# A change to a kernel

A Trainium2 kernel in Tile. Each change is traced through the code before it is run; then its result is given, and at the end why.

## The reference

~~~python
import jax, jax.numpy as jnp
from jax import lax
import numpy as np
D_MODEL = 1024
BATCH = 1
SEQ = 2048
DEPTH = 1
CHUNK = 64
HEAD_DIM = 64
N_HEADS_SB = 4
N_HEADS_CH = 8
CONV_CH = 256
CONV_WIDTH = 3
N_PREV_CHUNKS = 8
BAND = (N_PREV_CHUNKS + 1) * CHUNK
REL_CLIP = 128
Q_BLOCK = 128
D_SB = N_HEADS_SB * HEAD_DIM
D_CH = N_HEADS_CH * HEAD_DIM
D_MIX = D_SB + D_CH + CONV_CH
D_IN = 3 * D_SB + 3 * D_CH + 3 * CONV_CH
N_OUT_GROUPS = D_MIX // HEAD_DIM
D_FF = ((8 * D_MODEL // 3 + 255) // 256) * 256
EPS = 1e-6
kernel_name = "hybrid_stickbreak_chunkattn_shortconv_block"
def rmsnorm(x, w):
    xf = x.astype(jnp.float32)
    y = xf * lax.rsqrt(jnp.mean(xf * xf, axis=-1, keepdims=True) + EPS)
    return (y * w.astype(jnp.float32)).astype(x.dtype)
def group_rmsnorm(y, w):
    b, s, _ = y.shape
    yg = y.astype(jnp.float32).reshape(b, s, N_OUT_GROUPS, HEAD_DIM)
    yg = yg * lax.rsqrt(jnp.mean(yg * yg, axis=-1, keepdims=True) + EPS)
    return (yg.reshape(b, s, D_MIX) * w.astype(jnp.float32)).astype(y.dtype)
def to_heads(t):
    b, s, _ = t.shape
    return t.reshape(b, s, -1, HEAD_DIM).transpose(0, 2, 1, 3)
def from_heads(t):
    b, h, s, d = t.shape
    return t.transpose(0, 2, 1, 3).reshape(b, s, h * d)
def stick_breaking_attention(q, k, v):
    b, h, s, d = q.shape
    n = s // Q_BLOCK
    qb = (q.astype(jnp.float32) * (d ** -0.5)).reshape(b, h, n, Q_BLOCK, d)
    kb = k.astype(jnp.float32).reshape(b, h, n, Q_BLOCK, d)
    vb = v.astype(jnp.float32).reshape(b, h, n, Q_BLOCK, d)
    idx = jnp.arange(Q_BLOCK)
    after_mat = (idx[:, None] > idx[None, :]).astype(jnp.float32)
    diag_mask = idx[None, :] < idx[:, None]
    out = jnp.zeros((b, h, n, Q_BLOCK, d), jnp.float32)
    carry = jnp.zeros((b, h, n, Q_BLOCK), jnp.float32)
    for o in range(n):
        z = jnp.einsum('bhnqd,bhnkd->bhnqk', qb[:, :, o:], kb[:, :, :n - o])
        log_rest = jax.nn.log_sigmoid(-z)
        if o == 0:
            log_rest = jnp.where(diag_mask, log_rest, 0.0)
        after = jnp.einsum('bhnqj,js->bhnqs', log_rest, after_mat) + carry[:, :, o:, :, None]
        w = jnp.exp(jax.nn.log_sigmoid(z) + after)
        if o == 0:
            w = jnp.where(diag_mask, w, 0.0)
        out = out.at[:, :, o:].add(jnp.einsum('bhnqk,bhnkd->bhnqd', w, vb[:, :, :n - o]))
        carry = carry.at[:, :, o:].add(jnp.sum(log_rest, axis=-1))
    return out.reshape(b, h, s, d).astype(v.dtype)
def chunked_relpos_attention(q, k, v, rel_bias):
    b, h, s, d = q.shape
    nc = s // CHUNK
    pad = N_PREV_CHUNKS * CHUNK
    qc = (q.astype(jnp.float32) * (d ** -0.5)).reshape(b, h, nc, CHUNK, d)
    kpad = jnp.pad(k, ((0, 0), (0, 0), (pad, 0), (0, 0))).reshape(b, h, nc + N_PREV_CHUNKS, CHUNK, d)
    vpad = jnp.pad(v, ((0, 0), (0, 0), (pad, 0), (0, 0))).reshape(b, h, nc + N_PREV_CHUNKS, CHUNK, d)
    band_idx = jnp.arange(nc)[:, None] + jnp.arange(N_PREV_CHUNKS + 1)[None, :]
    kb = kpad[:, :, band_idx].reshape(b, h, nc, BAND, d).astype(jnp.float32)
    vb = vpad[:, :, band_idx].reshape(b, h, nc, BAND, d).astype(jnp.float32)
    scores = jnp.einsum('bhcqd,bhckd->bhcqk', qc, kb)
    p = jnp.arange(CHUNK)[:, None]
    m = jnp.arange(BAND)[None, :]
    rel = jnp.clip(N_PREV_CHUNKS * CHUNK + p - m, -REL_CLIP, REL_CLIP) + REL_CLIP
    bias = rel_bias.astype(jnp.float32)[:, rel]
    valid = jnp.repeat(band_idx >= N_PREV_CHUNKS, CHUNK, axis=1)
    scores = jnp.where(valid[None, None, :, None, :], scores + bias[None, :, None], -jnp.inf)
    probs = jax.nn.softmax(scores, axis=-1)
    out = jnp.einsum('bhcqk,bhckd->bhcqd', probs, vb)
    return out.reshape(b, h, s, d).astype(v.dtype)
def short_conv_mixer(gate_b, gate_c, xc, conv_w):
    hc = gate_c * xc
    y = lax.conv_general_dilated(
        hc, conv_w[:, None, :].astype(hc.dtype), window_strides=(1,),
        padding=[(CONV_WIDTH - 1, 0)], dimension_numbers=('NWC', 'WIO', 'NWC'),
        feature_group_count=CONV_CH)
    return gate_b * y
def swiglu(x, w_gate, w_up, w_down):
    return (jax.nn.silu(x @ w_gate) * (x @ w_up)) @ w_down
def setup_inputs(seed: int = 0) -> dict:
    key = jax.random.key(seed)
    ks = jax.random.split(key, 14)
    f32 = jnp.float32
    def gain(k, n):
        return 1.0 + 0.02 * jax.random.normal(k, (DEPTH, n), f32)
    return {
        "x": jax.random.normal(ks[0], (BATCH, SEQ, D_MODEL), f32),
        "attn_norm_w": gain(ks[1], D_MODEL),
        "w_in": jax.random.normal(ks[2], (DEPTH, D_MODEL, D_IN), f32) * D_MODEL ** -0.5,
        "q_norm_w": gain(ks[3], HEAD_DIM),
        "k_norm_w": gain(ks[4], HEAD_DIM),
        "rel_bias": 0.1 * jax.random.normal(ks[5], (DEPTH, N_HEADS_CH, 2 * REL_CLIP + 1), f32),
        "conv_w": jax.random.normal(ks[6], (DEPTH, CONV_WIDTH, CONV_CH), f32) * CONV_WIDTH ** -0.5,
        "out_norm_w": gain(ks[7], D_MIX),
        "w_out": jax.random.normal(ks[8], (DEPTH, D_MIX, D_MODEL), f32) * D_MIX ** -0.5,
        "ffn_norm_w": gain(ks[9], D_MODEL),
        "w_gate": jax.random.normal(ks[10], (DEPTH, D_MODEL, D_FF), f32) * D_MODEL ** -0.5,
        "w_up": jax.random.normal(ks[11], (DEPTH, D_MODEL, D_FF), f32) * D_MODEL ** -0.5,
        "w_down": jax.random.normal(ks[12], (DEPTH, D_FF, D_MODEL), f32) * D_FF ** -0.5,
    }
def reference(x, attn_norm_w, w_in, q_norm_w, k_norm_w, rel_bias, conv_w, out_norm_w,
              w_out, ffn_norm_w, w_gate, w_up, w_down):
    widths = [D_SB] * 3 + [D_CH] * 3 + [CONV_CH] * 3
    split_points = [int(v) for v in np.cumsum(widths)[:-1]]
    for l in range(DEPTH):
        h = rmsnorm(x, attn_norm_w[l])
        proj = h @ w_in[l]
        (q_a, k_a, v_a, q_b, k_b, v_b, g_b, g_c, x_c) = jnp.split(proj, split_points, axis=-1)
        y_sb = from_heads(stick_breaking_attention(to_heads(q_a), to_heads(k_a), to_heads(v_a)))
        qh = rmsnorm(to_heads(q_b), q_norm_w[l])
        kh = rmsnorm(to_heads(k_b), k_norm_w[l])
        y_ch = from_heads(chunked_relpos_attention(qh, kh, to_heads(v_b), rel_bias[l]))
        y_cv = short_conv_mixer(g_b, g_c, x_c, conv_w[l])
        y = group_rmsnorm(jnp.concatenate([y_sb, y_ch, y_cv], axis=-1), out_norm_w[l])
        x = x + y @ w_out[l]
        x = x + swiglu(rmsnorm(x, ffn_norm_w[l]), w_gate[l], w_up[l], w_down[l])
    return x
_drawn_inputs = setup_inputs
def setup_inputs(seed=0):
    import zlib
    import numpy as np
    out = dict(_drawn_inputs(seed))
    spreads = {}
    factors = {'q_norm_w': 4.525,
     'k_norm_w': 5.723,
     'out_norm_w': 3.726,
     'ffn_norm_w': 5.106,
     'rel_bias': 3.528}
    for name, (base, spread) in spreads.items():
        noise = np.random.default_rng([zlib.crc32(name.encode()), seed]).standard_normal(out[name].shape)
        drawn = base * np.exp(spread * noise) if base else spread * noise
        out[name] = __import__('jax').numpy.asarray(drawn.astype(out[name].dtype))
    for name, factor in factors.items():
        out[name] = (out[name] * factor).astype(out[name].dtype)
    return out
~~~

## The kernel

This version passes the check below. Parts that the changes do not touch are left out, as marked.

~~~python
from contextlib import ExitStack
from itertools import chain, islice
import concourse.bass as bass
import concourse.tile as tile
from concourse import mybir
from concourse._compat import with_exitstack
from concourse.masks import make_identity
F32 = mybir.dt.float32
F32R = mybir.dt.float32r
F16 = mybir.dt.float16
BF16 = mybir.dt.bfloat16
I32 = mybir.dt.int32
# ... lines 13 to 15 left out
D = 1024
KT = D // 128
HD = 64
EPS = 1e-6
NEG = -1e30
NEVER = -1e37
WSC = float(2 ** 14)
DOWN = float(2 ** -15)
GRP = 512
CW = 640
def run_all(steps):
    for _ in steps:
        pass
# ... lines 29 to 31 left out
def trunk(ctx: ExitStack, tc: tile.TileContext, x, anw, w_in, qnw, knw, biasx, conv_w, onw, w_out,
          fnw, w_gate, w_up, w_down, out):
    nc = tc.nc
    NTOK = x.shape[0]
    NB = NTOK // 128
# ... lines 37 to 40 left out
    HT = NTOK // 2
# ... lines 42 to 45 left out
    consts = ctx.enter_context(tc.tile_pool(name="consts", bufs=1))
    hp = ctx.enter_context(tc.tile_pool(name="hp", bufs=1))
    wp = ctx.enter_context(tc.tile_pool(name="wp", bufs=8))
    xp = ctx.enter_context(tc.tile_pool(name="xp", bufs=6))
    sp = ctx.enter_context(tc.tile_pool(name="sp", bufs=4))
    dp = ctx.enter_context(tc.tile_pool(name="dp", bufs=1, space=bass.MemoryType.DRAM))
    ps = ctx.enter_context(tc.tile_pool(name="ps", bufs=1, space=bass.MemoryType.PSUM))
    ident = consts.tile([128, 128], F32, name="ident")
# ... lines 54 to 66 left out
    qks = consts.tile([128, 3], F32, name="qks")
    halo = consts.tile([128, 2, 2], F32, name="halo")
    nc.vector.memset(halo, 0.0)
# ... lines 70 to 81 stand in the diff
        y = small(n, name + "y")
        t = small(n, name + "t")
        nc.vector.tensor_scalar(y.bitcast(I32), a.bitcast(I32), 1, None, op0=ALU.logical_shift_right)
        nc.vector.tensor_scalar(y.bitcast(I32), y.bitcast(I32), -1.0,
                                float(0x5F3759DF + 2 ** 30 - 2 ** 22), op0=ALU.mult, op1=ALU.add)
        for i in range(3):
            if n == 1:
                nc.vector.tensor_scalar(t, y, y, a, op0=ALU.mult, op1=ALU.mult)
            else:
                nc.vector.tensor_tensor(t, y, y, ALU.mult)
                nc.vector.tensor_tensor(t, t, a, ALU.mult)
            if i < 2:
                nc.vector.scalar_tensor_tensor(y, t, 1.5, y, op0=ALU.add, op1=ALU.mult)
            else:
                nc.vector.scalar_tensor_tensor(t, t, 0.5, y, op0=ALU.add, op1=ALU.mult)
                nc.vector.tensor_tensor(y, y, t, ALU.add)
        return y
# ... lines 99 to 105 left out
    def block(key):
        def cols(w, k, c, n):
# ... lines 108 to 119 left out
        ks = [slice(4 * i, 4 * i + 4) for i in range(2)]
# ... lines 121 to 127 left out
    wd = {}
    DS = {}
    INV = {}
    def descale(key, i):
        ds, one = DS[key]
        return ds[:, 0:1] if one else ds[:, i:i + 1]
# ... lines 134 to 162 stand in the diff
                    w = wp.tile([128, 2, D], F16, name="w16", tag="w16")
                    nc.sync.dma_start(w, t)
                    made.append(w)
# ... lines 166 to 180 stand in the diff
                                    op0=ALU.logical_shift_right)
            nc.vector.tensor_scalar(sc[:, :c].bitcast(I32), t[:, :c].bitcast(I32), -1.0, 204.0,
                                    op0=ALU.mult, op1=ALU.add)
            nc.vector.tensor_scalar(sc[:, :c].bitcast(I32), sc[:, :c].bitcast(I32), 23, None,
                                    op0=ALU.logical_shift_left)
# ... lines 186 to 216 stand in the diff
    def load_down(f, low):
        raw = wp.tile([128, D], F32, name="wr", tag="wr", bufs=4)
        nc.sync.dma_start(raw, w_down[f * 128:(f + 1) * 128, :])
        hi = wp.tile([128, D], F32R, name="wh", tag="w16")
        nc.scalar.copy(hi, raw)
        lo = wp.tile([128, D], F32R, name="wl", tag="w16")
        low.tensor_tensor(lo, raw, f32(hi), ALU.subtract)
        return hi, lo
    def hcols(g):
        return hp.tile([128, KT, GRP], F16, name=f"hh{g % len(HALVES[0])}"), \
            hp.tile([128, KT, GRP], F16, name=f"hl{g % len(HALVES[0])}")
# ... lines 228 to 242 stand in the diff
        gt = xp.tile([128, D], F32, name="gain", tag="gain", bufs=1)
        nc.sync.dma_start(gt, bass.AP(tensor=w.tensor, offset=w.offset, ap=[[0, 128], [1, D]]))
        if key not in GS:
            gs = consts.tile([128, 2], F32, name=f"gs{key}")
            m = small(1, "gm")
            nc.vector.tensor_reduce(m, gt, axis=AX.X, op=ALU.max, apply_absolute_value=True)
            nc.vector.tensor_scalar(m, m, 1e-30, None, op0=ALU.max)
            t = gs[:, 0:1].bitcast(I32)
            nc.vector.tensor_scalar(t, m.bitcast(I32), 23, None, op0=ALU.logical_shift_right)
            nc.vector.tensor_scalar(t, t, -1.0, float(2 * 127 + 9), op0=ALU.mult, op1=ALU.add)
            nc.vector.tensor_scalar(t, t, 23, None, op0=ALU.logical_shift_left)
            nc.vector.reciprocal(gs[:, 1:2], gs[:, 0:1])
            GS[key] = gs
            INV[key] = gs[:, 1:2]
        nc.vector.tensor_scalar(gt, gt, GS[key][:, 0:1], None, op0=ALU.mult)
# ... lines 258 to 272 stand in the diff
            nc.tensor.matmul(o, sh(k), ml(k), start=False, stop=False)
            nc.tensor.matmul(o, sl(k), mh(k), start=False, stop=(k == n - 1))
            yield cost
    VS = {}
    ZS = {}
# ... lines 278 to 283 left out
    def late_consts():
# ... lines 285 to 303 left out
        nc.vector.reciprocal(qks[:, 1:2], qks[:, 0:1])
        nc.vector.tensor_scalar(qks[:, 2:3], qks[:, 1:2], -1.0, None, op0=ALU.mult)
# ... lines 306 to 323 stand in the diff
                yield from self.ahead()
        def beside(self, steps):
            more = iter(()) if self.patient else self.ahead()
            self.patient = False
            for i, c in enumerate(steps):
                yield c
# ... lines 330 to 361 stand in the diff
            for t in range(0, 4, 2):
# ... lines 363 to 376 stand in the diff
        nc.scalar.activation(st[:, 0, :], src, AF.Copy, scale=scale)
        nc.vector.scalar_tensor_tensor(st[:, 1, :], src, scale, st[:, 0, :], op0=ALU.mult, op1=ALU.subtract)
        for part in range(2):
            nc.sync.dma_start(d[pair, half, part][:, c:c + GRP], st[:, part, :])
    def v_block(H, groups, W, c0, head0, prep=None):
# ... lines 382 to 387 left out
        def use(g, t, o):
            st = ap.tile([128, 2, 4, 2, HD], F16, name="vst", tag="vst")
            ov = o.rearrange("p (n d) -> p n d", d=HD)
            sv = st.rearrange("p b h a d -> p (b h) a d")
            nc.scalar.activation(sv[:, :, 0, :], ov, AF.Copy, scale=DOWN)
            nc.vector.scalar_tensor_tensor(sv[:, :, 1, :], ov, DOWN, sv[:, :, 0, :],
                                           op0=ALU.mult, op1=ALU.subtract)
            hf, c = where(g)
            b = c // 128 + t
            nc.sync.dma_start(vd[head0, hf][:, b:b + 2], st)
        yield from proj_N(H, groups, units, use, prep)
    def stick_qk(H, groups, W, pair):
        key = ("qk", pair)
        u = W.get(key)
        if pair not in ZS:
            zs = consts.tile([128, 2], F32, name=f"zs{pair}")
# ... lines 404 to 410 left out
    def chunk_qk(H, groups, W, pair):
# ... lines 412 to 414 left out
        def use(g, t, o):
# ... lines 416 to 425 left out
            if t == 2:
                nc.vector.tensor_scalar(a, a, -0.5 / HD, -0.5 * EPS, op0=ALU.mult, op1=ALU.add)
                r = rsqrt(a, 16, "qr")
                for b in (0, 2):
                    sv = qk[b].rearrange("p (n d) -> p n d", d=HD)
                    rb = r[:, 4 * b:4 * b + 8, None]
                    nc.gpsimd.tensor_tensor(sv, sv, rb.to_broadcast([128, 8, HD]), ALU.mult)
# ... lines 433 to 443 stand in the diff
        GB = {}
        def use_gc(g, o):
            gc = ap.tile([128, 520], F32, name="gc", tag="w2")
            nc.scalar.activation(gc[:, :512], o, AF.Copy, scale=descale(("cx", b), 0))
            HC[g] = gc
        def use_xc(g, o):
# ... lines 450 to 458 left out
            nc.vector.scalar_tensor_tensor(t1[:, :512], hc[:, 2:514], cw[:, b, 0:1], t1[:, :512],
                                           op0=ALU.mult, op1=ALU.add)
            GB[g] = t1
        def use_gb(g, o):
            t1 = GB[g]
            nc.vector.scalar_tensor_tensor(t1[:, :512], o, descale(("cb", b), 0), t1[:, :512],
# ... lines 465 to 493 stand in the diff
        n = len(vs)
        def high(i):
            nc.tensor.matmul(av, wh[:, i * 128:(i + 1) * 128], vs[i], start=first and i == 0,
                             stop=last and i == n - 1 > 0)
        high(0)
        for i, v in enumerate(vs):
            nc.tensor.matmul(av[:, :HD], wl[:, i * 128:(i + 1) * 128], v[:, 0, :], start=False,
                             stop=last and n == 1)
# ... lines 502 to 551 stand in the diff
            yield piece(b, n)
            b += n
# ... lines 554 to 585 stand in the diff
        more = 0 if half == 0 else (HT if stick else 512)
        K = ap.tile([128, HT + more], F16, name="k", tag="k")
        V = ap.tile([128, (HT + more) // 128, 2, HD], F16, name="v", tag="v")
        rows = slice(head % 2 * 64, head % 2 * 64 + 64)
        for j in range(2):
            at = slice(j * 64, j * 64 + 64)
# ... lines 592 to 603 left out
        for g in groups:
# ... lines 605 to 607 left out
            for j in range(2):
                src = qd[head // 2, half, j][rows, c:c + GRP]
                for i, q in enumerate((q1, q2)):
                    at = (i + j) % 2 * 64
                    nc.sync.dma_start(q[at:at + 64, :], src)
            for t in range(3, -1, -1):
                T = g * 4 + t
                cols = slice(t * 128, (t + 1) * 128)
                if stick:
# ... lines 617 to 625 stand in the diff
            nc.scalar.activation(sq, yt[:, i * 512:(i + 1) * 512], AF.Square)
            nc.vector.reduce_sum(a[:, 8 * i:8 * i + 8], sq.rearrange("p (n d) -> p n d", d=HD), axis=AX.X)
        nc.vector.tensor_scalar(a, a, -0.5 / HD, -0.5 * EPS, op0=ALU.mult, op1=ALU.add)
        r = rsqrt(a, 16, "yr")
        yv = yt.rearrange("p (n d) -> p n d", d=HD)
        nc.vector.tensor_tensor(yv, yv, r[:, :, None].to_broadcast([128, 16, HD]), ALU.mult)
# ... lines 632 to 644 stand in the diff
                cc = slice(cb * 256, (cb + 1) * 256)
                units = W.get(("o", cb))
                def use(g, t, o):
                    xs = xp.tile([128, 2, 256], F32, name="xs", tag="xs", bufs=2)
                    T = g * 4 + t
                    nc.sync.dma_start(xs, x[T * 128:T * 128 + 256, cc].rearrange("(b p) c -> p b c", p=128))
                    nc.vector.scalar_tensor_tensor(xs, o.rearrange("p (b c) -> p b c", b=2),
                                                   descale(("o", cb), 0), xs, op0=ALU.mult, op1=ALU.add)
                    for b in range(2):
                        nc.sync.dma_start(x1d[T + b][:, cc], xs[:, b, :])
                yield from proj_N(H, [g], units, use, prep if cb == 0 else None)
# ... lines 656 to 669 stand in the diff
    waiting = []
    clock = [0.0]
    done = set()
    def later(after, what):
        waiting.append((clock[0] + after, what))
        waiting.sort(key=lambda w: w[0])
    def fill():
        H = [{}, {}, {}]
        W = stream
        rows = [x_rows(H[0], HALVES[0]), x_rows(H[1], HALVES[1]), y_rows(H[2], HALVES[0])]
        for half, groups in enumerate(HALVES):
# ... lines 681 to 700 left out
    HALF = [("v", C_VA), ("qk", 0), ("qk", 1), ("cx", 0), ("cb", 0), ("v", C_VB), ("cqk", 0), ("cqk", 1),
            ("v", C_VB + 256), ("cqk", 2), ("cqk", 3), ("cx", 1), ("cb", 1)]
    OUT = [("o", cb) for cb in range(4)]
    FFN = [("gu", f) for f in range(NF)]
# ... lines 705 to 715 stand in the diff
        start = 3.6 * ng + 4 * unit
        whole = 3.6 * ng + 24 * unit
        src = fill()
        def run(upto):
            while clock[0] < upto:
                c = next(src, None)
                if c is None:
                    while waiting:
                        waiting.pop(0)[1]()
                    return False
                clock[0] += c
                while waiting and waiting[0][0] <= clock[0]:
                    waiting.pop(0)[1]()
            return True
        def count(half):
            bl = [NB - 4 * g - t for g in HALVES[half] for t in range(4)]
# ... lines 732 to 752 stand in the diff
            for head in range(12):
                need = (half, head // 2 if head < 4 else 2 + (head - 4) // 2)
                while need not in done:
                    run(clock[0] + 0.5)
                for p in attend(half, groups, head):
                    if origin is None:
# ... lines 759 to 781 stand in the diff
        X1 = {}
        H = HF[half]
        def product(u, g):
            steps = hidden(u, H[g])
# ... lines 786 to 790 left out
        def silu(f, o):
            sg = fp.tile([128, GRP], F32, name="sg", tag="sg", bufs=3)
# ... lines 793 to 801 left out
        def down(fs, G, W):
            for g in groups:
                for t in range(4):
# ... lines 805 to 811 stand in the diff
                            st, en = i == 0, i == len(fs) - 1
                            nc.tensor.matmul(o, gh[:, cs], wh[:, cc], start=st, stop=False)
                            nc.tensor.matmul(o, gh[:, cs], wl[:, cc], start=False, stop=False)
                            nc.tensor.matmul(o, gl[:, cs], wh[:, cc], start=False, stop=en)
# ... lines 816 to 820 left out
        ygain = []
        for fs in sets:
            G = {f: {} for f in fs}
            if half == 0 and prev is not None and blocks:
# ... lines 825 to 831 stand in the diff
                for g in groups:
                    run_all(frows[half].need(g, 2))
# ... lines 834 to 851 left out
        for g in groups:
            for t in range(4):
                T = g * 4 + t
                nc.sync.dma_start(out[T * 128:(T + 1) * 128, :], X1[T])
    ffn(0, HALVES[0])
    groups = HALVES[1]
    H = {}
    run_all(out_proj(H, groups, stream, y_rows(H, groups), frows[1]))
    ffn(1, groups)
def kernel(**inputs):
# ... lines 862 to 866 left out
    args = [nc.dram_tensor(n, a.shape, mybir.dt.from_np(a.dtype), kind="ExternalInput").ap()
            for n, a in arrays.items()]
    shape = arrays["in_x"].shape
    args.append(nc.dram_tensor("out_0", shape, F32, kind="ExternalOutput").ap())
# ... lines 871 to 886 left out
~~~

## The check

Each version is built for the chip and then run in the instruction-level simulator with its race detector on. The run must end, and the outputs must be finite and agree with the reference within bounds. A version can fail by a data race, a semaphore race, a deadlock, NaN or inf, wrong values, a read of memory that it has not written, or a refusal by the build. The simulator fills memory that was never written with NaN and refuses most reads of bytes that still belong to an earlier tile. Tile gives a tile its slot at its first write; tiles of one tag take their slots in the order in which the code first writes them, while other ready work may be reordered; a deadlock over slots is found when the kernel is built. The race detector takes semaphore waits and drains, with what follows from them, as order. Queue order serves between TensorE's matmuls and transposes, except in the row-tile case below; on another engine it does not order a compute instruction's write after an earlier compute instruction's read, whatever the distance. It also counts as data races, when nothing orders them, two engines on one PSUM bank and 32-partition quadrant, reads included; two matmuls from different row tiles of one tiling mode into one bank and quadrant; and two Pool instructions in which different Q7 cores both read or both write the same 16 partitions, the cores being counted from each operand's start partition. A wait on an engine's compute instruction covers its earlier compute instructions. Most reads of SBUF or PSUM bytes last written under another tensor's name are refused, padding included.

## Change 1, to the kernel above

~~~diff
--- before.py
+++ after.py
@@ -70,12 +70,45 @@
     ydr = [dp.tile([128, D], F32, name=f"ydr{t}") for t in range(NB)]
     x1d = [dp.tile([128, D], F32, name=f"x1d{t}") for t in range(NB)]
     ynd = [dp.tile([128, D], F32, name=f"ynd{t}") for t in range(NB)]
+    class Bank:
+        rings = {}
+        def __init__(self):
+            self.done = False
+            self.piece = running[0]
+            self.force = None
+        def read(self, what):
+            def once():
+                if not self.done:
+                    self.done = True
+                    what()
+            self.force = once
+            return once
+    running = [None]
+    def bank(name, bufs, cols=512):
+        ring = Bank.rings.setdefault(name, [])
+        if len(ring) == bufs:
+            old = ring.pop(0)
+            while not old.done:
+                old.force() if old.force is not None else advance(old.piece)
+        ring.append(Bank())
+        return ps.tile([128, cols], F32, name=name, tag=name, bufs=bufs), ring[-1]
     def acc():
-        return ps.tile([128, 512], F32, name="acc", tag="acc", bufs=2)
+        return bank("acc", 2)
     def sc1():
-        return ps.tile([128, 512], F32, name="sc", tag="sc", bufs=3)
+        return bank("sc", 3)
     def tpb():
-        return ps.tile([128, 512], F32, name="tp", tag="tp", bufs=2)
+        return bank("tp", 2)
+    def advance(p):
+        before, running[0] = running[0], p
+        wait = next(p[1], "over")
+        running[0] = before
+        if wait == "over":
+            line.remove(p)
+            traced[p[2]] -= 1
+        else:
+            p[0] = wait or 1
+    line = []
+    traced = [None, None]
     def small(n, name, dt=F32):
         return sp.tile([128, n], dt, name=name, tag=f"{name}{n}", bufs=4)
     def rsqrt(a, n, name):
@@ -134,29 +167,25 @@
     class Weights:
         def __init__(self, plan):
             self.plan = plan
-            self.raw, self.ready = {}, {}
+            self.raw, self.ready, self.steps = {}, {}, {}
             self.at = 0
+            self.paced = True
         def load(self, n):
-            if n >= len(self.plan) or n in self.raw or self.plan[n] in wd:
+            if n >= len(self.plan) or n in self.raw or n in self.ready or self.plan[n] in wd:
                 return
-            key = self.plan[n]
-            shape, one, gain, srcs = block(key)
-            ss = small(2, "ws", BF16)
+            shape, one, gain, srcs = block(self.plan[n])
             tiles = []
-            for i, unit in enumerate(srcs):
+            for unit in srcs:
                 raw = wp.tile([128, D], F32, name="wr", tag="wr", bufs=4)
                 rv = raw.rearrange(f"p ({shape[0]}) -> p {shape[0]}", **shape[1])
                 for put, src in unit:
                     nc.sync.dma_start(put(rv), src)
-                with nc.allow_low_precision(reason="a bound, to a factor of two"):
-                    nc.scalar.activation(junk(), raw, AF.Square, accum_out=ss[:, i:i + 1])
                 tiles.append(raw)
-            self.raw[n] = ss, tiles
+            self.raw[n] = tiles
         def split(self, n):
             if n >= len(self.plan) or n in self.ready:
                 return
             key = self.plan[n]
-            shape, one, gain, srcs = block(key)
             if key in wd and n not in self.raw:
                 made = []
                 for t in wd[key]:
@@ -166,15 +195,22 @@
                 self.ready[n] = made
                 return
             self.load(n)
-            ss, tiles = self.raw.pop(n)
+            shape, one, gain, srcs = block(key)
+            tiles = self.raw.pop(n)
+            self.ready[n] = made = []
             m = len(tiles)
-            o = tpb()
+            c = 1 if one else m
+            ss = small(2, "ws", BF16)
+            for i, raw in enumerate(tiles):
+                with nc.allow_low_precision(reason="a bound, to a factor of two"):
+                    nc.scalar.activation(junk(), raw, AF.Square, accum_out=ss[:, i:i + 1])
+            yield 3.0
+            o, bk = tpb()
             if one:
                 for i in range(m):
                     nc.tensor.matmul(o[:, 0:1], ones, ss[:, i:i + 1], start=i == 0, stop=i == m - 1)
             else:
                 nc.tensor.matmul(o[:, 0:m], ones, ss[:, 0:m], start=True, stop=True)
-            c = 1 if one else m
             t = small(2, "wt")
             sc = small(2, "wsc")
             nc.vector.tensor_scalar(t[:, :c].bitcast(I32), o[:, :c].bitcast(I32), 24, None,
@@ -186,31 +222,37 @@
             ds = consts.tile([128, 2], F32, name=f"ds{len(DS)}")
             nc.vector.reciprocal(ds[:, :c], sc[:, :c])
             nc.vector.tensor_scalar(ds[:, :c], ds[:, :c], INV[gain], None, op0=ALU.mult)
+            bk.done = True
             DS[key] = ds, one
-            made = []
+            wd[key] = [dp.tile([128, 2, D], F16, name=f"wd{len(wd)}_{i}") for i in range(m)]
             for i, raw in enumerate(tiles):
+                yield 1.5
                 w = wp.tile([128, 2, D], F16, name="w16", tag="w16")
                 nc.scalar.activation(raw, raw, AF.Copy, scale=sc[:, 0:1] if one else sc[:, i:i + 1])
                 nc.scalar.copy(w[:, 0, :], raw)
                 nc.gpsimd.tensor_tensor(w[:, 1, :], raw, w[:, 0, :], ALU.subtract)
+                nc.sync.dma_start(wd[key][i], w)
                 made.append(w)
-            wd[key] = [dp.tile([128, 2, D], F16, name=f"wd{len(wd)}_{i}") for i in range(m)]
-            for w, t in zip(made, wd[key]):
-                nc.sync.dma_start(t, w)
-            self.ready[n] = made
-        def ahead(self):
-            self.split(self.at)
-            self.load(self.at + 1)
+        def start(self, n, after=0.0):
+            self.steps[n] = self.split(n)
+            if self.paced:
+                later(after, lambda: self.more(n))
+            else:
+                run_all(self.steps[n])
+        def more(self, n):
+            after = next(self.steps[n], None)
+            if after is not None:
+                later(after, lambda: self.more(n))
         def get(self, key):
             n = self.at
             assert self.plan[n] == key, (key, self.plan[n])
             self.at += 1
-            self.split(n)
+            if n not in self.steps:
+                self.steps[n] = self.split(n)
+            run_all(self.steps[n])
             self.load(n + 1)
-            if n:
-                self.ahead()
-            else:
-                later(6.0, self.ahead)
+            self.start(n + 1, 2.0)
+            self.load(n + 2)
             shape = SH_T if block(key)[0] is SH_T else SH_N
             v = f"p ({shape[0]}) -> p {shape[0]}"
             return [tuple(w[:, j, :].rearrange(v, **shape[1]) for j in range(2)) for w in self.ready.pop(n)]
@@ -228,15 +270,17 @@
     def to_T(xn, hh, hl, t):
         cs = slice(t * 128, (t + 1) * 128)
         for i in range(2):
-            p = sc1()
+            p, bk = sc1()
             ks = slice(4 * i, 4 * i + 4)
             for k in range(4):
                 c = (4 * i + k) * 128
                 nc.tensor.transpose(p[:, k * 128:(k + 1) * 128], xn[:, c:c + 128], ident)
-            pk = p.rearrange("p (k c) -> p k c", k=4)
-            nc.scalar.copy(hh[:, ks, cs], pk)
-            nc.vector.tensor_tensor(hl[:, ks, cs], pk, hh[:, ks, cs], ALU.subtract)
+            def parts(pk=p.rearrange("p (k c) -> p k c", k=4), ks=ks):
+                nc.scalar.copy(hh[:, ks, cs], pk)
+                nc.vector.tensor_tensor(hl[:, ks, cs], pk, hh[:, ks, cs], ALU.subtract)
+            parts = bk.read(parts)
             yield 0.45
+            parts()
     GS = {}
     def gain_row(key):
         w = {"a": anw, "o": onw, "f": fnw}[key]
@@ -258,15 +302,16 @@
         return gt
     def junk():
         return xp.tile([128, D], BF16, name="junk", tag="junk", bufs=1)
-    def rms_rows(xt, gain, xo=None):
-        xo = xt if xo is None else xo
-        ss = small(1, "ss")
-        nc.scalar.activation(junk(), xt, AF.Square, accum_out=ss)
-        a = small(1, "sa")
-        nc.vector.tensor_scalar(a, ss, -0.5 / D, -0.5 * EPS, op0=ALU.mult, op1=ALU.add)
-        r = rsqrt(a, 1, "rr")
-        nc.vector.scalar_tensor_tensor(xo, xt, r, gain, op0=ALU.mult, op1=ALU.mult)
-        return xo
+    def rms_rows(tiles, gain):
+        a = small(2, "sa")
+        for i, xt in enumerate(tiles):
+            nc.scalar.activation(junk(), xt, AF.Square, accum_out=a[:, i:i + 1])
+        yield 0.0
+        nc.vector.tensor_scalar(a, a, -0.5 / D, -0.5 * EPS, op0=ALU.mult, op1=ALU.add)
+        r = rsqrt(a, 2, "rr")
+        for i, xt in enumerate(tiles):
+            nc.vector.scalar_tensor_tensor(xt, xt, r[:, i:i + 1], gain, op0=ALU.mult, op1=ALU.mult)
+        yield 0.0
     def mm3(o, sh, sl, mh, ml, n, cost=0.65):
         for k in range(n):
             nc.tensor.matmul(o, sh(k), mh(k), start=(k == 0), stop=False)
@@ -306,18 +351,29 @@
         for b in range(2):
             nc.sync.dma_start(cw[:, b, :], conv_w[:, b * 128:(b + 1) * 128].rearrange("t p -> p t"))
     class Rows:
-        def __init__(self, H, groups, make):
-            self.H, self.make = H, make
+        def __init__(self, H, groups, fetch, norm=None):
+            self.H, self.fetch, self.norm = H, fetch, norm
             self.todo = [(g, t) for g in groups for t in (0, 2)]
             self.made = set()
+            self.got = {}
             self.patient = False
+        def get(self, g, t):
+            if (g, t) not in self.got:
+                self.got[g, t] = [self.fetch(g, b) for b in (t, t + 1)]
+            return self.got[g, t]
         def ahead(self):
             if self.todo:
                 g, t = self.todo.pop(0)
                 if t == 0:
                     self.H[g] = hcols(g)
-                for b in (t, t + 1):
-                    yield from to_T(self.make(g, b), *self.H[g], b)
+                tiles = self.get(g, t)
+                if t == 0:
+                    self.get(g, 2)
+                if self.norm is not None:
+                    yield from self.norm(tiles)
+                for b, xt in zip((t, t + 1), tiles):
+                    yield from to_T(xt, *self.H[g], b)
+                del self.got[g, t]
                 self.made.add((g, t))
         def need(self, g, t):
             while (g, t) not in self.made:
@@ -330,32 +386,41 @@
                 if i % 4 == 3:
                     yield from islice(more, 1)
             yield from more
+    def normed(key):
+        gain = []
+        def norm(tiles):
+            if not gain:
+                gain.append(gain_row(key))
+            yield from rms_rows(tiles, gain[0])
+        return norm
     def x_rows(H, groups):
-        gain = []
-        def make(g, b):
+        def fetch(g, b):
             xt = xp.tile([128, D], F32, name="xt", tag="xt")
             r0 = g * GRP + b * 128
             nc.sync.dma_start(xt, x[r0:r0 + 128, :])
-            if not gain:
-                gain.append(gain_row("a"))
-            return rms_rows(xt, gain[0])
-        return Rows(H, groups, make)
+            return xt
+        return Rows(H, groups, fetch, normed("a"))
     def y_rows(H, groups):
-        def make(g, b):
+        def fetch(g, b):
             yt = xp.tile([128, D], F32, name="yt", tag="xt")
             nc.sync.dma_start(yt, ynd[g * 4 + b])
             return yt
-        return Rows(H, groups, make)
+        return Rows(H, groups, fetch)
+    def behind(what):
+        if stream.paced:
+            later(0.8, what)
+        else:
+            what()
     def proj_T(H, groups, u, use, between=None):
         wh, wl = u
         for g in groups:
             hh, hl = H[g]
             if between is not None and g == groups[-1]:
                 yield from between()
-            o = acc()
+            o, bk = acc()
             yield from mm3(o, lambda k: wh[:, k, :], lambda k: wl[:, k, :], lambda k: hh[:, k, :],
                            lambda k: hl[:, k, :], KT)
-            use(g, o)
+            behind(bk.read(lambda g=g, o=o: use(g, o)))
     def proj_N(H, groups, units, use, prep=None):
         for g in groups:
             hh, hl = H.get(g, (None, None))
@@ -363,14 +428,14 @@
                 if prep is not None:
                     yield from prep.need(g, t)
                     hh, hl = H[g]
-                o = acc()
+                o, bk = acc()
                 steps = chain.from_iterable(
                     mm3(o[:, s * 256:(s + 1) * 256], lambda k, cs=cs: hh[:, k, cs],
                         lambda k, cs=cs: hl[:, k, cs], lambda k: units[k // 4][0][:, k % 4],
                         lambda k: units[k // 4][1][:, k % 4], KT, 0.33)
                     for s, cs in ((s, slice((t + s) * 128, (t + s + 1) * 128)) for s in range(2)))
                 yield from prep.beside(steps) if prep is not None else steps
-                use(g, t, o)
+                behind(bk.read(lambda g=g, t=t, o=o: use(g, t, o)))
     def put_parts(src, pair, g, d, scale):
         half, c = where(g)
         st = ap.tile([128, 2, 520], F16, name="st", tag="w2")[:, :, :GRP]
@@ -433,11 +498,12 @@
                 for w in range(2):
                     later(9.0 + 4.0 * w, lambda w=w, both=dict(qk): finish(g, w, both))
         def finish(g, w, both):
-            tp = tpb()
+            tp, bk = tpb()
             for b in range(4):
                 src = both[b // 2 * 2][:, (b % 2) * 256 + w * 128:(b % 2) * 256 + w * 128 + 128]
                 nc.tensor.transpose(tp[:, b * 128:(b + 1) * 128], src, ident)
             put_parts(tp, 2 + pair, g, (qd, kd)[w], nw[:, w:w + 1])
+            bk.done = True
         yield from proj_N(H, groups, units, use)
     def conv_block(H, groups, W, b, between=None):
         HC = {}
@@ -465,29 +531,36 @@
                                            op0=ALU.mult, op1=ALU.mult)
             later(3.0, lambda: finish(g, t1))
         def finish(g, t1):
-            tp = tpb()
+            tp, bk = tpb()
             for i in range(4):
                 nc.tensor.transpose(tp[:, i * 128:(i + 1) * 128], t1[:, i * 128:(i + 1) * 128], ident)
             yc = ap.tile([128, 520], F32, name="yc", tag="w2")
             nc.scalar.copy(yc[:, :512], tp)
+            bk.done = True
             for i in range(4):
                 nc.sync.dma_start(ydr[g * 4 + i][:, 768 + 128 * b:896 + 128 * b], yc[:, i * 128:(i + 1) * 128])
         u = W.get(("cx", b))
         yield from proj_T(H, groups, u[0], use_gc)
         yield from proj_T(H, groups, u[1], use_xc)
         yield from proj_T(H, groups, W.get(("cb", b))[0], use_gb, between)
-    def transposed(src, n):
+    def turned(src, n):
         wh = ap.tile([128, CW], F16, name="wth", tag="wth")
         wl = ap.tile([128, CW], F16, name="wtl", tag="wtl")
-        for b0, b1 in ([(0, 3), (3, 5)] if n == 5 else [(0, n)]):
-            tp = tpb()
+        parts = [(0, 3), (3, 5)] if n == 5 else [(0, n)]
+        tps = []
+        for b0, b1 in parts:
+            tps.append(tpb())
+            for b in range(b0, b1):
+                nc.tensor.transpose(tps[-1][0][:, (b - b0) * 128:(b - b0 + 1) * 128],
+                                    src[:, b * 128:(b + 1) * 128], ident)
+        yield
+        for (tp, bk), (b0, b1) in zip(tps, parts):
+            nc.scalar.activation(wh[:, b0 * 128:b1 * 128], tp[:, :(b1 - b0) * 128], AF.Copy, scale=WSC)
+        yield
+        for (tp, bk), (b0, b1) in zip(tps, parts):
+            bk.done = True
             s = slice(b0 * 128, b1 * 128)
-            c = slice(0, (b1 - b0) * 128)
-            for b in range(b0, b1):
-                nc.tensor.transpose(tp[:, (b - b0) * 128:(b - b0 + 1) * 128],
-                                    src[:, b * 128:(b + 1) * 128], ident)
-            nc.scalar.activation(wh[:, s], tp[:, c], AF.Copy, scale=WSC)
-            nc.vector.scalar_tensor_tensor(wl[:, s], tp[:, c], WSC, wh[:, s], op0=ALU.mult,
+            nc.vector.scalar_tensor_tensor(wl[:, s], tp[:, :(b1 - b0) * 128], WSC, wh[:, s], op0=ALU.mult,
                                            op1=ALU.subtract)
         return wh, wl
     def weighted(av, wh, wl, vs, first, last):
@@ -502,50 +575,55 @@
         for i in range(1, n):
             high(i)
     def put_y(T, head, av, f):
+        av, bk = av
+        yield
+        bk.done = True
         u = ap.tile([128, 2 * HD], F32, name="yu", tag="yu")
         nc.scalar.activation(u, av, AF.Copy, scale=f)
+        yield
         nc.gpsimd.tensor_tensor(u[:, :HD], u[:, :HD], u[:, HD:], ALU.add)
         nc.sync.dma_start(ydr[T][:, head * HD:(head + 1) * HD], u[:, :HD])
     def scores(Q, cols, K, k0, n, diagonal=False):
         q1, q2 = Q
-        z = sc1()
+        z, bk = sc1()
         kc = K[:, k0:k0 + n]
         nc.tensor.matmul(z[:, :n], q1[:, cols], kc, start=True, stop=False)
         if diagonal:
             nc.tensor.matmul(z[:, :128], identb, never, start=False, stop=False)
         nc.tensor.matmul(z[:, :n], q2[:, cols], kc, start=False, stop=True)
-        return z[:, :n]
+        return z[:, :n], bk
     def open_av():
-        return ps.tile([128, 2 * HD], F32, name="av", tag="av", bufs=1)
+        return bank("av", 1, 2 * HD)
     def stick_tile(T, head, K, k0, Q, V, cols):
         state = {}
         def piece(b, n):
             N = n * 128
-            r = {}
-            def front():
-                z = scores(Q, cols, K, (b - k0) * 128, N, b == T)
+            def steps():
+                z, bk = scores(Q, cols, K, (b - k0) * 128, N, b == T)
+                yield
+                bk.done = True
                 be = ap.tile([128, CW], F32, name="be", tag="be")
                 if b == T:
                     state["re"] = ap.tile([128, NB * 128 + 8], F32, name="re", tag="re")
                     nc.gpsimd.memset(state["re"][:, 0:1], 1.0)
                 e = state["re"][:, (b - T) * 128:(b - T) * 128 + N + 1]
                 re = e[:, 1:N + 1]
-                r["w"] = be
+                nc.scalar.activation(re, z, AF.Sigmoid, scale=ZS[head // 2][:, 1:2])
                 nc.scalar.activation(be[:, :N], z, AF.Sigmoid, scale=ZS[head // 2][:, 0:1])
-                nc.scalar.activation(re, z, AF.Sigmoid, scale=ZS[head // 2][:, 1:2])
+                yield
                 nc.vector.tensor_tensor_scan(re, re, zero.to_broadcast([128, N]),
                                              1.0 if b == T else e[:, 0:1], ALU.mult, ALU.add)
                 MUL.tensor_tensor(be[:, 0:N], be[:, 0:N], e[:, 0:N], ALU.mult)
-            def mid():
-                r["T"] = transposed(r["w"], n)
-            def back():
+                yield 5
+                w = yield from turned(be, n)
+                yield 5
                 if b == T:
                     state["av"] = open_av()
                 av = state["av"]
-                weighted(av, *r["T"], [V[:, b + i - k0] for i in range(n)], b == T, b + n == NB)
+                weighted(av[0], *w, [V[:, b + i - k0] for i in range(n)], b == T, b + n == NB)
                 if b + n == NB:
-                    put_y(T, head, av, VS[head])
-            return front, mid, back, n
+                    yield from put_y(T, head, av, VS[head])
+            return steps(), n
         b = T
         while b < NB:
             n = min(4, NB - b)
@@ -554,32 +632,34 @@
     def chunk_tile(T, head, K, k0, Q, V, cols, bias):
         n = min(5, NB - T)
         c0 = (T - k0) * 128
-        r = {}
-        def front():
+        def steps():
             s = ap.tile([128, CW], F32, name="s", tag="be")
             parts = [(0, 320), (320, 320)] if n == 5 else [(0, n * 128)]
             m = small(2, "m")
-            for i, (a, w) in enumerate(parts):
-                z = scores(Q, cols, K, c0 + a, w)
+            zs = [scores(Q, cols, K, c0 + a, w) for a, w in parts]
+            yield
+            for i, ((z, bk), (a, w)) in enumerate(zip(zs, parts)):
+                bk.done = True
                 nc.vector.tensor_tensor_reduce(s[:, a:a + w], z, bias[:, a:a + w], 1.0, NEG, ALU.add,
                                                ALU.max, m[:, i:i + 1])
             nm = small(1, "nm")
             other = m[:, 1:2] if len(parts) == 2 else m[:, 0:1]
             nc.vector.tensor_scalar(nm, m[:, 0:1], other, qks[:, 2:3], op0=ALU.max, op1=ALU.mult)
+            yield
             tot = small(1, "tot")
             nc.scalar.activation(s[:, :n * 128], s[:, :n * 128], AF.Exp, bias=nm, scale=qks[:, 1:2],
                                  accum_out=tot)
+            yield 2
             f = small(1, "f")
             nc.vector.reciprocal(f, tot)
             nc.vector.tensor_tensor(f, f, VS[head], ALU.mult)
-            r["s"], r["f"] = s, f
-        def mid():
-            r["T"] = transposed(r["s"], n)
-        def back():
+            yield 3
+            w = yield from turned(s, n)
+            yield 5
             av = open_av()
-            weighted(av, *r["T"], [V[:, T + b - k0] for b in range(n)], True, True)
-            put_y(T, head, av, r["f"])
-        yield front, mid, back, n
+            weighted(av[0], *w, [V[:, T + b - k0] for b in range(n)], True, True)
+            yield from put_y(T, head, av, f)
+        yield steps(), n
     def attend(half, groups, head):
         k0 = min(groups) * 4
         stick = head < 4
@@ -617,9 +697,11 @@
                     yield from stick_tile(T, head, K, k0, (q1, q2), V, cols)
                 else:
                     yield from chunk_tile(T, head, K, k0, (q1, q2), V, cols, bias)
-    def y_norm(T, gain, tmp):
+    def y_fetch(T):
         yt = xp.tile([128, D], F32, name="yt", tag="xt")
         nc.sync.dma_start(yt, ydr[T])
+        return yt
+    def y_norm(T, yt, gain, tmp):
         a = small(16, "ya")
         for i in range(2):
             sq = tmp()[:, :512]
@@ -632,13 +714,15 @@
         nc.gpsimd.tensor_tensor(yt, yt, gain, ALU.mult)
         nc.sync.dma_start(ynd[T], yt)
     def y_norms(half):
-        assert traced[half], half
+        assert traced[half] == 0, (half, traced)
         groups = HALVES[half]
         gain = gain_row("o")
         for i, g in enumerate(groups):
             for t in range(4):
-                later(6.0 * (4 * i + t), lambda T=g * 4 + t: y_norm(
-                    T, gain, lambda: ap.tile([128, 520], F32, name="ysq", tag="w2")))
+                def start(T=g * 4 + t):
+                    yt = y_fetch(T)
+                    later(5.0, lambda: y_norm(T, yt, gain, lambda: ap.tile([128, 520], F32, name="ysq", tag="w2")))
+                later(6.0 * (4 * i + t), start)
     def out_proj(H, groups, W, prep, rows):
         for g in groups:
             for cb in range(4):
@@ -656,14 +740,11 @@
                 if g == groups[-1] and cb in (1, 2) and len(groups) > 1:
                     yield from rows.ahead()
     def ffn_rows(H, groups):
-        gain = []
-        def make(g, b):
+        def fetch(g, b):
             xt = xp.tile([128, D], F32, name="xf", tag="xt")
             last_row[where(g)[0]] = nc.sync.dma_start(xt, x1d[g * 4 + b])
-            if not gain:
-                gain.append(gain_row("f"))
-            return rms_rows(xt, gain[0])
-        return Rows(H, groups, make)
+            return xt
+        return Rows(H, groups, fetch, normed("f"))
     HF = [{}, {}]
     last_row = [None, None]
     frows = [ffn_rows(HF[i], groups) for i, groups in enumerate(HALVES)]
@@ -705,11 +786,11 @@
     stream = Weights(HALF * 2 + OUT * len(HALVES[0]) + FFN + OUT * len(HALVES[1]) + FFN)
     def hidden(u, h):
         (wh, wl), (hh, hl) = u, h
-        o = acc()
+        o, bk = acc()
+        bk.done = True
         yield from mm3(o, lambda k: wh[:, k, :], lambda k: wl[:, k, :], lambda k: hh[:, k, :],
                        lambda k: hl[:, k, :], KT)
         return o
-    traced = [False, False]
     def weave():
         ng = len(HALVES[0])
         unit = 5.2 * ng
@@ -732,21 +813,21 @@
             return (4 * sum((b + 3) // 4 for b in bl) + 8 * len(bl),
                     4 * sum(bl) + 8 * sum(min(5, b) for b in bl))
         ends = [whole + start + 8.0, 2 * whole + 11.6 * unit / 1.4]
-        line = []
-        LAG1, LAG2 = 3, 5
         BLK = 0.5
-        def stage(i, gap):
-            for j, lag in ((1, LAG1), (2, LAG2), (0, 0)):
-                if 0 <= i - lag < len(line) and line[i - lag] is not None:
-                    line[i - lag][j]()
-                    if j == 2:
-                        line[i - lag] = None
-                        traced[0] = traced[0] or i - lag == first_half - 1
-                run(clock[0] + gap / 3)
-        i = 0
-        first_half = count(0)[0]
+        def beat(gap):
+            for p in list(line):
+                p[0] -= 1
+                if p[0] == 0:
+                    advance(p)
+            run(clock[0] + gap / 3)
+        def stage(p, half, gap):
+            beat(gap)
+            beat(gap)
+            line.append([1, p, half])
+            beat(gap)
         for half, groups in enumerate(HALVES):
             pieces, blocks = count(half)
+            traced[half] = pieces
             origin = None
             spent = 0.0
             at = 0
@@ -759,23 +840,19 @@
                         origin = clock[0]
                         step = (ends[half] - origin + BLK * blocks) / pieces
                     at += 1
-                    spent += BLK * p[3]
-                    gap = max(0.0, origin + at * step - spent - clock[0])
-                    line.append(p)
-                    stage(i, gap)
-                    i += 1
-        for _ in range(LAG2):
-            stage(i, 1.0)
-            i += 1
-        traced[1] = True
+                    spent += BLK * p[1]
+                    stage(p[0], half, max(0.0, origin + at * step - spent - clock[0]))
+        while line:
+            beat(1.0)
         run(1e9)
+        stream.paced = False
     with tc.tile_pool(name="ap", bufs=1) as ap0:
         class _Pool:
             BUFS = dict(k=2, q=4, be=5, re=2, w2=8, wth=3, wtl=3, v=2, vst=1, yu=2, bias=2)
             def tile(self, shape, dt, name, tag):
                 return ap0.tile(shape, dt, name=name, tag=tag, bufs=self.BUFS[tag])
         ap = _Pool()
-        with tc.manual_schedule(engines={mybir.EngineType.PE}):
+        with tc.manual_schedule(engines={mybir.EngineType.PE, mybir.EngineType.DVE, mybir.EngineType.Activation}):
             weave()
     fp = ctx.enter_context(tc.tile_pool(name="fp", bufs=1))
     def ffn(half, groups):
@@ -805,7 +882,8 @@
                     cs = slice(t * 128, (t + 1) * 128)
                     for c in range(2):
                         cc = slice(c * 512, (c + 1) * 512)
-                        o = sc1()
+                        o, bk = sc1()
+                        bk.done = True
                         for i, f in enumerate(fs):
                             gh, gl = G[f][g]
                             wh, wl = W[f]
@@ -825,7 +903,7 @@
                 T = blocks.pop(0)
                 if not ygain:
                     ygain.append(gain_row("o"))
-                y_norm(T, ygain[0], lambda: fp.tile([128, GRP], F32, name="ysq", tag="sg", bufs=3))
+                y_norm(T, y_fetch(T), ygain[0], lambda: fp.tile([128, GRP], F32, name="ysq", tag="sg", bufs=3))
             if prev is None:
                 u, v = [stream.get(("gu", f)) for f in fs]
                 gate = {}
~~~

### Trace

1. Hunks in order.
 - `Bank`/`bank`/`advance`: rings over the PSUM tags acc (2), sc (3), tp (2); pieces kept in `line`.
 - `Weights`: `split` becomes a generator; tags wr (4), w16 (8), `wd`, `ws2`.
 - `to_T`: evacuation goes into `parts`, behind a yield.
 - `rms_rows`: two tiles at once, tag `sa2`. `Rows`: fetch and norm separated, prefetch of (g,2), tag xt (6).
 - `behind`: projection evacuations 0.8 later.
 - `turned`, `put_y`, `stick_tile`, `chunk_tile`: step generators; `finish`, `scores` take a bank; be, wth, wtl, av.
 - `y_norm` split into fetch and norm; `traced` becomes a counter.
 - `beat`/`stage` replace the lags.
 - Manual schedule now also covers DVE and Activation. `hidden` and `down` mark their banks done at once.

2. PSUM space. Tags acc 2, sc 3, tp 2, av 1 give 8 tiles of one bank each (av is `[128, 128]`, padded to a bank). That equals the 8 banks which the Trainium skill's PSUM page gives, and is unchanged.

3. Can a PSUM slot be taken in program order before its old reader is traced, which in-order ACT and DVE would turn into a cycle? `bank` pops the oldest when `len(ring) == bufs` and loops `while not old.done`, calling `force` or `advance(old.piece)`. For acc, `bk.read(...)` is set after mm3 and before the next `acc()`, so the third acc finds a force. For sc in `to_T`, `parts = bk.read(parts)` stands before the yield. For sc and tp in a piece, `running[0]` is the piece, set by `advance`. In `split` and both `finish` functions no yield lies between `tpb()` and `bk.done = True`. Reads are therefore traced before reuse.

4. Re-entry: could `advance` enter a generator already running? `turned` with n = 5 takes two of the two tp slots: ring [A,B] becomes [B,P1], then [P1,P2], so P never pops its own. The forced steps (copy, subtract, `bk.done`) open no bank. `once` sets `self.done` before `what()`, so no evacuation runs twice. Scores for n = 5 take two of three sc slots; no self-pop.

5. Beats for consecutive pieces. A piece is appended with count 1 and runs scores at beat 0. Stick: sigmoids 1, scan 2, transposes 7, high copy 8, low copy 9, weighted 14, `put_y` activation 15, end 16. Chunk: scores 0, reduce 1, exp 2, reciprocal 4, transposes 7, then the same 8, 9, 14, 15, 16. The next piece is three beats behind, so its `open_av` comes at 17, after 15.
 - wth/wtl: written at 8, last read at 14; pieces write at 8, 11, 14, 17. The fourth needs the first, read at 14: three slots serve.
 - be: 1 to 7, about three live of five.
 - `f1` (4 slots): written at 4, 7, 10, 13, 16, the first read at 15: it fits by one beat. A forced sc step can bring the fifth to 15, but `for p in list(line)` runs the older piece first.

6. av in a stick tile: `open_av` is called by the first piece, so `Bank.piece` is that piece, while `put_y` runs in the last. If another tile called `open_av` with the bank undone, `advance` would reach a finished generator and `line.remove(p)` would raise. The next piece would have to gain three beats on a tile's last piece: one from a forced sc and two from a forced tp. For stick pieces, one bank each, that takes three other sc allocations and two tp allocations, each set between two beats. Only the first chunk piece after head 3, with n = 5, gets there more easily. Possible in principle, not shown by the lines.

7. Could forced steps finish a piece that `beat` then touches? The forced ends are the sc, tp and av `done` lines, each followed by another yield, `yield` after the activation in `put_y` included. A forced piece stays in `line`.

8. `traced[half] = pieces`. `count` gives 4·Σ⌈b/4⌉ + 8·len; `stick_tile` yields ⌈(NB−T)/4⌉ pieces for four heads, `chunk_tile` one for eight. Each ends in exactly one decrement, so zero is reached. It now comes at beat 16, about a third of a stage after the old five. Where `y_norms` is called is in lines left out, so the margin of the assert cannot be read.

9. Weights. `get(n)` drains split n, loads n+1, starts n+1 after 2.0, loads n+2. Raw tiles held: two of n+1 and two of n+2 in four wr slots; those of n were read by its split. Pending `more(n)` calls after a drain get None from an exhausted generator. `ready[n]` and `wd[key]` are filled early, but the only one to take the tiles out of `ready`, `get`, does so after `run_all`. A same-key re-read from `wd` comes at least four plan entries later (OUT), after the drained split has traced its stores. `INV[gain]` is set in `gain_row`, for `"a"` and `"f"` called in the first `norm` before its first yield, which matches the old first `make`.

10. `rms_rows`: `a` is `[128, 2]`; both columns are written by `accum_out` before the tensor_scalar. `rsqrt(a, 2, ...)` takes the tensor_tensor branch, the one used with 16. `r[:, i:i + 1]` is a legal per-partition scalar. Values are the same formula.

11. Prefetch of DRAM rows: is `x1d` or `ynd` read before its writer is traced? `frows.ahead` runs at cb 1 and 2 of the last group and reads the first group, whose final `use` is 0.8 late while cb 0 alone takes over 5 per pair. Closed for x1d. `y_rows` reads blocks 2 and 3 of the same group earlier; y_norm blocks are 6 apart plus 5, after about whole + 3.6·ng + 9·unit, while the out-projection starts near 2·whole. With ng = 2 that is some 150 units of slack against 47.

12. Live xt tiles: two current, two prefetched, one from `y_fetch` (5 long, 6 apart): five of six. The gain tag (1 slot) keeps its old creation order.

13. `behind` delays `put_parts` by 0.8, and `attend` loads K and V once `need in done`. The lines adding to `done` are left out. The cqk `finish` already runs at 9 and 13 through `later`, so some delay must exist there; whether it covers 0.8 more cannot be read. For `waiting`, items of equal time keep their order under the stable sort.

14. End of `weave`: `while line: beat(1.0)`, then `run(1e9)` flushes `waiting`, then `paced = False`. Later `acc()` and `sc1()` calls find only done banks, and `hidden`/`down` mark theirs. By then the manual schedule has been left.

15. Weighing. No printed line gives a certain fault. Open are the `done` timing (an unwritten DRAM read, G), the `traced` assert (H) and the av owner (H). In-order ACT and DVE make slot cycles the main class of risk; the forced reads in `bank` close it for PSUM and the beat counts close it for wth, be and `f1`. The riskiest access is the reuse of av, closed by `put_y`'s `bk.done = True` one beat after `weighted`. The forecast is a pass, with moderate confidence.

Verdict before the run: it passes the check (chance of passing: 63 in 100).

### Result

The version produced NaN or inf.

~~~text
NonfiniteError: x1d10_125 has 32768 nan elements, 25%
~~~

## Trying a fix

Tile `x1d10` holds 128 × 1024 = 131072 elements, so 32768, 25%, is one block of 256 columns. In `out_proj`, `use` reads `cc` and `cb` from the enclosing loop. The change queues it by `behind(bk.read(...))`, 0.8 later. After the last pair, t = 2, the loop rebinds both before that call, so rows g*4+2 and g*4+3 go to the next block with its descale. In the last group `rows.ahead` yields after cb 1 and 2 and lets those calls run in time, but cb 0 lands in block 1: block 0 stays unwritten. T = 10 fits if `HALVES[0]` likely ends with group 2. A repair must fix both names when `use` is defined; flushing would lose the delay. The other printed callbacks bind their loop variables or run under per-call names.

~~~diff
--- before.py
+++ after.py
@@ -729,5 +729,5 @@
                 cc = slice(cb * 256, (cb + 1) * 256)
                 units = W.get(("o", cb))
-                def use(g, t, o):
+                def use(g, t, o, cb=cb, cc=cc):
                     xs = xp.tile([128, 2, 256], F32, name="xs", tag="xs", bufs=2)
                     T = g * 4 + t
~~~

Each delayed `use` now keeps its own columns and scale, so all four blocks of rows 8 to 15 are written once, before `run(1e9)` ends and the feed-forward part reads the last group. No tile, slot or yield is added. Wrong blocks in the earlier group are cured too. A fault behind this one remains possible, in the later feed-forward part or in left-out callbacks that read changing names; a pass is likelier than not. Chance of passing: 77 in 100.

The patched version passed the check.

The pass bears out binding `cb` and `cc`: the patch, not run on a chip, cures the fault and keeps every deferral, adding no order. That group 2 ends its half, and that this half is rows 8 to 15, are guesses at the left-out `HALVES` line. That `fill` runs `out_proj` for the first half is inferred too, from its printed `y_rows(H[2], HALVES[0])` and the plan given to `Weights`; the call stands in lines left out. The blocks of the earlier group rest on the code; the message shows none. "A repair must fix both names when `use` is defined" is too strict: flushing before each rebinding would cure the fault too, and would lose the delay only for a block's last pair.

## Why change 1 failed

The deciding rule is Python's, and the code shows it: a function reads the names of its enclosing function when it is called, not when it is defined. The lambda in `proj_N` fixes only `g`, `t` and `o`.

Before the change `use(g, t, o)` ran inside `proj_N`, before the loop moved on. A chip would be harmed: the misplaced writes leave whatever bytes DRAM held, and use another block's descale.

The trace in hindsight. Step 11 went wrong. It noted that the first group's "final `use` is 0.8 late" and closed x1d on timing alone, assuming that a late `use` still writes its own columns. The printed `x1d[T + b][:, cc]`, with `cc` assigned in `for cb in range(4)` and `def use(g, t, o)` binding neither name, shows otherwise. Walking one boundary, `cb` 0 to `cb` 1, with nothing but `W.get` between, would have shown it.

Step 13 looked at the same delay, only for `done`. Step 15's "No printed line gives a certain fault" falls with step 11: the printed `use` and `behind` give one wherever `out_proj` runs for more than one column block while `paced` is true. After `weave`, `paced = False` makes the calls immediate again for the second half.

The possible faults in steps 6, 8 and 13, the av owner, the `traced` assert and the `done` timing, stand unchanged in the patched version, whose run met none of them. Step 8's "about a third of a stage after the old five" is a miscount that decided nothing: the old code ran a piece's `front` in the third part of its stage and its `back` in the second part of the fifth stage after, 14 beats later, so beat 16 comes two thirds of a stage after the old mark.

To carry over. When a callback that ran at once is deferred, list every name it reads from an enclosing function and check, for each call, whether that name is bound anew before the callback runs. In a loop, the last call of each trip is the first to check.
